# A change to a kernel

A Trainium2 kernel in raw Bass for eight cores. Each change is traced through the code before it is run; then its result is given, and at the end why.

## The inputs

From the reference program:

~~~python
D_MODEL = 1024
BATCH = 32
SEQ = 2048
DEPTH = 1
DEC_BATCH = 32
DEC_SEQ = 64
PAST_LEN = 4096
CHUNK = 64
N_HEADS = 8
HEAD_DIM = 64
ATT_DIM = N_HEADS * HEAD_DIM
BAND_CHUNKS = 8
BAND_PAST = BAND_CHUNKS * CHUNK
MAX_REL = 128
CONV_DIM = 512
CONV_W = 3
D_FF = -(-8 * D_MODEL // (3 * 256)) * 256
IN_DIM = 3 * CONV_DIM + 3 * ATT_DIM + 2 * D_MODEL
RMS_EPS = 1e-6
NEG_INF = -1e30
def setup_inputs(seed: int = 0) -> dict:
    key = jax.random.key(seed)
    ks = jax.random.split(key, 20)
    kv_rows = min(BAND_PAST, PAST_LEN)
    n = jax.random.normal
    f32 = jnp.float32
    return {
        "x_prompt": n(ks[0], (BATCH, SEQ, D_MODEL), f32),
        "x_sample": n(ks[1], (DEC_BATCH, DEC_SEQ, D_MODEL), f32),
        "state_conv": n(ks[2], (DEPTH, DEC_BATCH, CONV_W - 1, CONV_DIM), f32),
        "cache_k": n(ks[3], (DEPTH, DEC_BATCH, kv_rows, N_HEADS, HEAD_DIM), f32),
        "cache_v": n(ks[4], (DEPTH, DEC_BATCH, kv_rows, N_HEADS, HEAD_DIM), f32),
        "g_mix": 1.0 + 0.1 * n(ks[5], (DEPTH, D_MODEL), f32),
        "w_in": n(ks[6], (DEPTH, D_MODEL, IN_DIM), f32) * D_MODEL ** -0.5,
        "w_conv": n(ks[7], (DEPTH, CONV_W, CONV_DIM), f32) * CONV_W ** -0.5,
        "w_conv_out": n(ks[8], (DEPTH, CONV_DIM, D_MODEL), f32) * CONV_DIM ** -0.5,
        "rel_bias": 0.5 * n(ks[9], (DEPTH, N_HEADS, 2 * MAX_REL + 1), f32),
        "w_attn_out": n(ks[10], (DEPTH, ATT_DIM, D_MODEL), f32) * ATT_DIM ** -0.5,
        "w_out": n(ks[11], (DEPTH, D_MODEL, D_MODEL), f32) * D_MODEL ** -0.5,
        "g_ffn": 1.0 + 0.1 * n(ks[12], (DEPTH, D_MODEL), f32),
        "w_ff1": n(ks[13], (DEPTH, D_MODEL, D_FF), f32) * D_MODEL ** -0.5,
        "w_ff3": n(ks[14], (DEPTH, D_MODEL, D_FF), f32) * D_MODEL ** -0.5,
        "w_ff2": n(ks[15], (DEPTH, D_FF, D_MODEL), f32) * D_FF ** -0.5,
        "g_final": 1.0 + 0.1 * n(ks[16], (D_MODEL,), f32),
    }
~~~

## The kernel

This version passes the check below. Parts that the changes do not touch are left out, as marked.

~~~python
import numpy as np
from contextlib import ExitStack
import concourse.bass as bass
import concourse.mybir as mybir
from concourse.bass_utils import run_bass_kernel_spmd
F32 = mybir.dt.float32
BF16 = mybir.dt.bfloat16
AF = mybir.ActivationFunctionType
ALU = mybir.AluOpType
NCORES = 8
D = 1024
DFF = 2816
NH = 8
CD = 512
AD = 512
IN_DIM = 5120
SEQ = 2048
PB = 4
SB = 4
SL = 64
KVR = 512
NS = 4
NSCR = 5
EPS = 1e-6
NEG = -1e30
NT = PB * 4 + 1
LAST = NT - 1
KG = [(0, 8), (8, 8), (16, 6)]
RING = (0, 1, 2)
PAIRS = ((3, 4), (5, 6))
OBANK = 7
FIRST_HALVES = 4
LAST_HALVES = 2
class Tile2:
    def __init__(self, h, width, base=0):
        self.h = h
        self.width = width
        self.base = base
    def ap(self, off, dims, p0=0, pn=128):
        return bass.AP(self.h, p0 * self.width + self.base + off, [[self.width, pn]] + [list(d) for d in dims])
# ... lines 41 to 60 left out
def unit_uses():
    out = [(0, "q"), (0, "k")]
    for t in range(NT):
        for name, *_ in unit_table():
            ahead = name in ("q", "k")
            if not ahead or t + 1 < NT:
                out.append((t + ahead, name))
    return out
def kept_in(ui):
    return (2, 1, 0, 1, 2)[ui % 5]
def is_prompt(t):
    return t < LAST
def stores_kv(t):
    return t == LAST or t % 4 == 3
def subs(t):
    return 4 if t < LAST else 2
def cols(t):
    return 128 * subs(t)
def heads(t):
    return 8 * subs(t)
def first_block(t, i):
    return max(0, 4 - (t % 4) * 4 - i // 8) if is_prompt(t) else 0
def dense_table():
    out = [("conv", 0, 0)]
    for c in range(4):
        out += [("conv", c, 1), ("conv", c + 1, 0) if c < 3 else ("g", 0), ("conv", c, 2)]
    return out + [("g", m) for m in range(1, 16)]
DENSE = dense_table()
HALVES = 2 * len(DENSE) + 8
def halves_by(t, i, part):
    n = heads(t) + 3
    if i < 0:
        return FIRST_HALVES
    return FIRST_HALVES + (HALVES - FIRST_HALVES - LAST_HALVES) * (2 * i + part + 1) // (2 * n)
def dense_between(x0, x1):
    return [DENSE[x // 2] for x in range(x0, min(x1, 2 * len(DENSE))) if x % 2]
def co_between(x0, x1):
    return [x - 2 * len(DENSE) for x in range(max(x0, 2 * len(DENSE)), x1)]
def plan_groups():
    order, bank, before = {}, {}, {}
    holder = [None] * 8
    at = [0]
    count = [0]
    def book(key, banks):
        bank[key] = banks[0]
        before[key] = [holder[b] for b in banks if holder[b] is not None]
        for b in banks:
            holder[b] = key
    def end(key):
        count[0] += 1
        order[key] = count[0]
    def whole(key, ring=range(8)):
        at[0] = (at[0] + 1) % len(ring)
        book(key, (ring[at[0]],))
        end(key)
    def dense(t, x0, x1):
        for x in range(x0, x1):
            if x >= 2 * len(DENSE):
                whole(("co", t, x - 2 * len(DENSE)), RING)
                continue
            kind, *rest = DENSE[x // 2]
            key = (kind, t, *rest)
            if x % 2 == 0:
                at[0] = (at[0] + 1) % 3
                book(key, (RING[at[0]],))
            else:
                end(key)
    def keys(t, part):
        for m in part:
            whole(("k", t, m))
    for sub in range(4):
        whole(("t1", 0, sub))
    for m in range(4):
        whole(("q", 0, m))
    keys(0, range(4))
    for sub in range(4):
        whole(("v", 0, sub))
    for t in range(NT):
        n, ahead = heads(t), t + 1 < NT
        dense(t, 0, FIRST_HALVES)
        for i in range(n + 3):
            if i < n:
                book(("s", t, i), PAIRS[i % 2])
                end(("s", t, i))
            dense(t, halves_by(t, i - 1, 1), halves_by(t, i, 0))
# ... lines 146 to 155 left out
            if i >= 10 and (i - 10) % 8 == 0:
                whole(("ot", t, (i - 10) // 8), RING)
        dense(t, HALVES - LAST_HALVES, HALVES)
        if ahead:
            for sub in range(subs(t + 1)):
                whole(("t1", t + 1, sub))
        for m in range(8):
            whole(("ao", t, m))
        if ahead:
            for m in range(4):
                whole(("q", t + 1, m))
        for sub in range(subs(t)):
            for hf in range(2):
                whole(("wo", t, sub, hf))
            if sub >= 2:
                whole(("t2", t, sub - 2))
        if ahead:
            keys(t + 1, (0, 1))
        whole(("t2", t, subs(t) - 2))
        if ahead:
            keys(t + 1, (2,))
        whole(("t2", t, subs(t) - 1))
        if ahead:
            keys(t + 1, (3,))
            if stores_kv(t + 1):
                for sub in range(subs(t + 1)):
                    whole(("ks", t + 1, sub))
        for i in range(11):
            for jj in range(4):
                whole(("f", t, i, jj))
        for hf in range(2):
            for sub in range(subs(t)):
                book(("f2", t, hf, sub), (hf * 4 + sub,))
                end(("f2", t, hf, sub))
        if ahead:
            for sub in range(subs(t + 1)):
                whole(("v", t + 1, sub))
    return order, bank, before
def plan_scratch():
    slot, before, nth = {}, {}, {}
    holder = [None] * NSCR
    count = [0] * NSCR
    def book(key):
        s = len(slot) % NSCR
        slot[key] = s
        before[key] = holder[s]
        holder[s] = key
        if key[0] in ("ks", "vs"):
            count[s] += 1
            nth[key] = count[s]
    for t in range(NT):
        ahead = t + 1 < NT and stores_kv(t + 1)
        for c in range(4):
            book(("cc", t, c))
# ... lines 210 to 212 left out
        if ahead:
            for sub in range(subs(t + 1)):
                book(("ks", t + 1, sub))
        for c in range(22):
            book(("silu", t, c))
# ... lines 218 to 221 left out
def build_program():
    nc = bass.Bass("TRN2", target_bir_lowering=False)
    def din(name, shape):
        return nc.dram_tensor(name, shape, F32, kind="ExternalInput")
    def dout(name, shape):
        return nc.dram_tensor(name, shape, F32, kind="ExternalOutput")
# ... lines 228 to 247 left out
    ks = dout("ks", [SB, KVR, AD])
    vs = dout("vs", [SB, KVR, AD])
    units = unit_table()
    NU = len(units)
    unit_no = {u[0]: i for i, u in enumerate(units)}
    wsc = nc.dram_tensor("wsc", [NU, 128, 4096], BF16, kind="Internal")
# ... lines 254 to 263 left out
    order, bank, bank_before = plan_groups()
    slot, slot_before, slot_nth = plan_scratch()
    with ExitStack() as es:
        def sbt(name, shape, dtp):
            width = int(np.prod(shape[1:]))
            return Tile2(es.enter_context(nc.sbuf_tensor(name, shape, dtp)), width)
        xbuf = [sbt(f"xbuf{i}", [128, 4, 1024], F32) for i in range(2)]
        xcache = Tile2(xbuf[1].h.bitcast(BF16), 8192)
        xn = [sbt(f"xn{i}", [128, 1024], BF16) for i in range(4)]
        xnT = sbt("xnT", [128, 8, 512], BF16)
        xnT2 = sbt("xnT2", [128, 8, 512], BF16)
        qT = sbt("qT", [128, 4, 512], BF16)
# ... lines 276 to 283 left out
        arena_h = es.enter_context(nc.sbuf_tensor("arena", [128, 8192], F32))
        arena = Tile2(arena_h, 8192)
        arena_bf = Tile2(arena_h.bitcast(BF16), 16384)
        near = sbt("near", [128, NH, 256], F32)
        far = sbt("far", [128, NH], F32)
        cut = sbt("cut", [1, 192], BF16)
        P = [sbt(f"P{i}", [128, 640], BF16) for i in range(2)]
        PT = [sbt(f"PT{i}", [128, 640], BF16) for i in range(2)]
# ... lines 292 to 298 left out
        gfin = sbt("gfin", [128, 1024], F32)
        ident = sbt("ident", [128, 128], BF16)
        gmixc = sbt("gmixc", [128, 8], F32)
        gffnc = sbt("gffnc", [128, 8], F32)
        wcT = sbt("wcT", [128, 3, 4], F32)
        mhalf = sbt("mhalf", [128, 1], F32)
        stats = [[sbt(f"st{n}_{s}", [128, 4], F32) for s in range(4)] for n in range(3)]
        ps_h = es.enter_context(nc.psum_tensor("ps", [128, 4096], F32))
        psf = [Tile2(ps_h, 4096, 512 * i) for i in range(8)]
        psb = [Tile2(ps_h.bitcast(BF16), 8192, 1024 * i) for i in range(8)]
        def sem(name):
            return es.enter_context(nc.semaphore(name))
        group_done = sem("group_done")
        f2_done = sem("f2_done")
        init_done = sem("init_done")
        ident_done = sem("ident_done")
        sq_done, eps_done, rstd_done = sem("sq_done"), sem("eps_done"), sem("rstd_done")
        xn_done, xnT_done = sem("xn_done"), sem("xnT_done")
        q_done, k_done, ks_done, v_done, vs_done = sem("q_done"), sem("k_done"), sem("ks_done"), sem("v_done"), sem("vs_done")
        cc_done, u_done, tap_done, z_done = sem("cc_done"), sem("u_done"), sem("tap_done"), sem("z_done")
        prefix_done = sem("prefix_done")
        vmix_done = sem("vmix_done")
        gate_done = sem("gate_done")
        max_done, p_done = sem("max_done"), sem("p_done")
        near_done, bias_done = sem("near_done"), sem("bias_done")
        pt_dve_done, pt_act_done = sem("pt_dve_done"), sem("pt_act_done")
        rsum_done, o_done, oT_done = sem("rsum_done"), sem("o_done"), sem("oT_done")
        ma_done, mb_done, merged_done = sem("ma_done"), sem("mb_done"), sem("merged_done")
        x1_done, silu_done, h_done, x2_done, y_done = sem("x1_done"), sem("silu_done"), sem("h_done"), sem("x2_done"), sem("y_done")
        keep_sem = [sem(f"wkeep{i}") for i in range(NS)]
        w_sem = [sem(f"wload{i}") for i in range(NS)]
        cast_sem = [sem(f"wcast{i}") for i in range(NS)]
        x_sem = [sem(f"xload{i}") for i in range(8)]
        g_sem, gfin_sem, taps_sem = [sem("gmix"), sem("gffn")], sem("gfin"), sem("taps")
        near_sem, far_sem = sem("bias_near"), sem("bias_far")
        su_sem = [sem(f"sample_u{c}") for c in range(4)]
        cache_sem = [sem(f"cache{i}") for i in range(2)]
        kv_sem = [sem(f"kvstore{i}") for i in range(NSCR)]
        cs_sem = sem("convstore")
        pk_sem = [sem("ksthrough"), sem("vsthrough")]
        y_sem = [sem(f"ystore{i}") for i in range(8)]
        norm_number, xn_number = {}, {}
        for sub in range(4):
# ... lines 342 to 348 left out
        def xn_no(kind, t, sub):
            return xn_number[kind, t, sub]
        def kv_no(t, sub):
            return 4 * ([x for x in range(NT) if stores_kv(x)].index(t)) + sub + 1
        def unit_count(t, i):
            return 32 * t + i + 1
        def two_back(t, i):
            if i >= 2:
                return t, i - 2
            return (t - 1, heads(t - 1) + i - 2) if t else None
        def wait_group(e, kind, key):
            e.wait_ge(group_done, order[(kind,) + tuple(key)])
        def wait_transposed(e, t, i):
            e.wait_ge(pt_act_done if i % 2 else pt_dve_done, 16 * t + i // 2 + 1)
        def wait_evicted(e, key):
            kind, t = key[0], key[1]
            if kind == "t1":
                e.wait_ge(xnT_done, xn_no(0, t, key[2]))
            elif kind == "t2":
                e.wait_ge(xnT_done, xn_no(1, t, key[2]))
            elif kind == "q":
                e.wait_ge(q_done, 4 * t + key[2] + 1)
            elif kind == "k":
                e.wait_ge(k_done, 4 * t + key[2] + 1)
            elif kind == "ks":
                e.wait_ge(ks_done, kv_no(t, key[2]))
            elif kind == "v":
                if stores_kv(t):
                    e.wait_ge(vs_done, kv_no(t, key[2]))
                else:
                    e.wait_ge(v_done, 4 * t + key[2] + 1)
            elif kind == "conv":
                e.wait_ge([cc_done, u_done, z_done][key[3]], 4 * t + key[2] + 1)
            elif kind == "g":
                e.wait_ge(gate_done, 16 * t + key[2] + 1)
            elif kind == "s":
                e.wait_ge(p_done, unit_count(t, key[2]))
            elif kind == "pt":
                wait_transposed(e, t, key[2])
            elif kind == "pv":
                e.wait_ge(o_done, 4 * t + key[2] + 1)
            elif kind == "ot":
# ... lines 391 to 402 left out
        def wait_bank(e, key):
            for old in bank_before[key]:
                wait_evicted(e, old)
        def wait_scratch(e, key):
            old = slot_before[key]
            if old is None:
                return
            kind, t = old[0], old[1]
            if kind in ("ks", "vs"):
                e.wait_ge(kv_sem[slot[old]], 16 * slot_nth[old])
            elif kind == "cc":
                e.wait_ge(u_done, 4 * t + old[2] + 1)
            elif kind == "acc":
                e.wait_ge(z_done, 4 * t + old[2] + 1)
            elif kind == "mb":
                e.wait_ge(merged_done, 8 * t + old[2] + 1)
            elif kind == "silu":
                e.wait_ge(h_done, 22 * t + old[2] + 1)
        def w_ap(t, name, kc, c0, n):
            return wring[use_no[t, name] % NS].ap(kc * units[unit_no[name]][2] + c0, [[1, n]])
        def wait_weights(e, t, name):
            wait_unit_loaded(e, use_no[t, name])
        def wait_unit_loaded(e, n):
            cast, k = arrival[n]
            e.wait_ge(cast_sem[n % NS] if cast else w_sem[n % NS], 16 * k)
        def wait_slot(e, n):
            if n >= NS:
                wait_unit_used(e, n - NS)
                if n - NS in keeping:
                    e.wait_ge(keep_sem[n % NS], 16 * keeping[n - NS])
        def unit_end(t, name):
            if name == "q":
                return ("q", t, 3)
            if name == "k":
                return ("ks", t, subs(t) - 1) if stores_kv(t) else ("k", t, 3)
            if name == "v":
                return ("v", t, subs(t) - 1)
# ... lines 440 to 449 left out
            return ("f2part", t, int(name[3]), int(name[5]))
        def wait_unit_used(e, n):
            end = unit_end(*uses[n])
            if end[0] != "f2part":
                e.wait_ge(group_done, order[end])
            elif end[3] == 2:
                wait_group(e, "f2", (end[1], end[2], subs(end[1]) - 1))
            else:
                e.wait_ge(f2_done, 2 * (2 * end[1] + end[2]) + end[3] + 1)
        def cur_buf(t):
            return t % 2
        def key_tile(t, cur):
            if not is_prompt(t):
                return kTs, 256
            return kT[cur_buf(t) if cur else 1 - cur_buf(t)], 512
        def cache_keys(pair, odd):
            return Tile2(kT[odd].h, 2048) if pair == 0 else Tile2(xcache.h, 8192, 2048 * odd)
        def cache_values(pair, odd):
            return Tile2(va[odd].h, 2048) if pair == 0 else Tile2(xcache.h, 8192, 4096 + 2048 * odd)
        allow = nc.allow_non_contiguous_dma(reason="small one-time / strided loads")
        allow.__enter__()
        def sync_program(e):
            load_x(e, 0)
            e.dma_start(out=gmixc.ap(0, [[1, 8]]), in_=bass.AP(g_mix, 0, [[8, 128], [1, 8]])).then_inc(g_sem[0], 16)
            e.dma_start(out=wcT.ap(0, [[1, 12]]), in_=bass.AP(w_conv, 0, [[12, 128], [1, 12]])).then_inc(taps_sem, 16)
            e.dma_start(out=near.ap(0, [[1, 2048]]), in_=bass.AP(bias_near, 0, [[2048, 128], [1, 2048]])).then_inc(near_sem, 16)
            e.dma_start(out=far.ap(0, [[1, 8]]), in_=bass.AP(bias_far, 0, [[8, 128], [1, 8]])).then_inc(far_sem, 16)
            e.dma_start(out=gffnc.ap(0, [[1, 8]]), in_=bass.AP(g_ffn, 0, [[8, 128], [1, 8]])).then_inc(g_sem[1], 16)
            e.dma_start(out=gfin.ap(0, [[1, 1024]]), in_=bass.AP(g_fin, 0, [[0, 128], [1, 1024]])).then_inc(gfin_sem, 16)
            for n, (t, name) in enumerate(uses):
                if name == "g1" and t + 1 < NT:
# ... lines 481 to 487 left out
        def load_prefixes(e):
            e.wait_ge(z_done, 4 * LAST)
            e.wait_ge(cs_sem, 16 * 16)
            for c in range(4):
                e.dma_start(out=ubuf[c].ap(0, [[66, SB], [1, 2]]),
                            in_=bass.AP(sconv, c * 1024, [[8, 128], [2, SB], [1, 2]])).then_inc(su_sem[c], 16)
        def load_x(e, t):
            p = t % 2
            for sub in range(subs(t)):
                if t >= 2:
                    e.wait_ge(y_sem[4 * p + sub], 16 * ((t - 2) // 2 + 1))
                if is_prompt(t):
                    src = bass.AP(xp, ((t // 4) * SEQ + (t % 4) * 512 + sub * 128) * D, [[D, 128], [1, D]])
                else:
                    src = bass.AP(xs, sub * 128 * D, [[D, 128], [1, D]])
                e.dma_start(out=xbuf[p].ap(sub * 1024, [[1, 1024]]), in_=src).then_inc(x_sem[4 * p + sub], 16)
        def unit_place(n):
            ui = unit_no[uses[n][1]]
            return ui, units[ui][1] * units[ui][2]
        def keep_weights(e, n):
            ui, sz = unit_place(n)
            wait_unit_loaded(e, n)
            e.dma_start(out=bass.AP(wsc, ui * 128 * 4096, [[4096, 128], [1, sz]]),
                        in_=wring[n % NS].ap(0, [[1, sz]])).then_inc(keep_sem[n % NS], 16)
        def load_weights(e, n):
            ui, sz = unit_place(n)
            wait_slot(e, n)
            e.wait_ge(keep_sem[kept_at[ui] % NS], 16 * keeping[kept_at[ui]])
            e.dma_start(out=wring[n % NS].ap(0, [[1, sz]]),
                        in_=bass.AP(wsc, ui * 128 * 4096, [[4096, 128], [1, sz]])).then_inc(w_sem[n % NS], 16)
        def pool_rstd(e, kind, t):
            for sub in range(subs(t)):
                st, k = stats[kind][sub], norm_number[kind, t, sub]
                e.wait_ge(sq_done, k)
                e.tensor_scalar(out=st.ap(1, [[1, 1]]), in0=st.ap(0, [[1, 1]]), scalar1=EPS, scalar2=None,
                                op0=ALU.add).then_inc(eps_done, 1)
                e.wait_ge(eps_done, k)
                e.tensor_tensor(out=st.ap(2, [[1, 1]]), in0=st.ap(1, [[1, 1]]), in1=mhalf.ap(0, [[1, 1]]),
                                op=ALU.pow).then_inc(rstd_done, 1)
        def pool_cast(e, n0, n1):
            for n in range(n0, n1):
                if not arrival[n][0]:
                    continue
                ui, sz = unit_place(n)
                wait_slot(e, n)
                e.dma_start(out=wring[n % NS].ap(0, [[1, sz]]),
                            in_=bass.AP(wu, ui * 128 * 4096, [[4096, 128], [1, sz]])).then_inc(cast_sem[n % NS], 16)
        def pool_cache(e, pair):
            e.dma_start(out=vmix.ap(pair * 512, [[1, 512]], p0=0, pn=64),
                        in_=bass.AP(cv, ((2 * pair + 1) * KVR + KVR - SL) * AD, [[AD, 64], [1, AD]])).then_inc(cache_sem[pair], 16)
            for odd in range(2):
                src = (2 * pair + odd) * 128 * 2048
                e.dma_start(out=cache_keys(pair, odd).ap(0, [[1, 2048]]),
                            in_=bass.AP(ckT, src, [[2048, 128], [1, 2048]])).then_inc(cache_sem[pair], 16)
                e.dma_start(out=cache_values(pair, odd).ap(0, [[1, 2048]]),
                            in_=bass.AP(cvr, src, [[2048, 128], [1, 2048]])).then_inc(cache_sem[pair], 16)
# ... lines 544 to 609 left out
        def pe_transposes(e, kind, t, sub):
            key = (("t1", "t2")[kind], t, sub)
            b = bank[key]
            e.wait_ge(xn_done, xn_no(kind, t, sub))
            wait_bank(e, key)
            for kc in range(8):
                ins = e.transpose(out=psb[b].ap(kc * 128, [[1, 128]]), in_=xn[sub].ap(kc * 128, [[1, 128]]),
                                  identity=ident.ap(0, [[1, 128]]))
            ins.then_inc(group_done, 1)
        def pe_feature_group(e, key, t, name, c0, rhs, nk):
            b = bank[key]
            wait_bank(e, key)
            for kc in range(nk):
                ins = e.matmul(psf[b].ap(0, [[1, cols(t)]]), lhsT=w_ap(t, name, kc, c0, 128),
                               rhs=rhs.ap(kc * 512, [[1, cols(t)]]), start=(kc == 0), stop=(kc == nk - 1))
            ins.then_inc(group_done, 1)
        def pe_token_group(e, key, t, name, sub, lhs):
            b = bank[key]
            wait_bank(e, key)
            for kc in range(8):
                ins = e.matmul(psf[b].ap(0, [[1, 512]]), lhsT=lhs.ap(kc * 512 + sub * 128, [[1, 128]]),
                               rhs=w_ap(t, name, kc, 0, 512), start=(kc == 0), stop=(kc == 7))
            ins.then_inc(group_done, 1)
        def pe_dense(e, t, x0, x1):
            for x in range(x0, x1):
# ... lines 635 to 651 left out
                if x % 2:
                    ins.then_inc(group_done, 1)
        def pe_cut(e, out):
            e.matmul(out, lhsT=cut.ap(0, [[1, 128]], pn=1), rhs=cut.ap(128, [[1, 64]], pn=1), start=False, stop=True,
                     skip_group_check=True)
        def pe_scores(e, t, i):
# ... lines 658 to 664 left out
            if is_prompt(t):
# ... lines 666 to 672 left out
                e.matmul(psf[b + 1].ap(0, [[1, n]]), lhsT=q, rhs=own.ap(hc * stride, [[1, n]], p0=hp, pn=64),
                         start=True, stop=True).then_inc(group_done, 1)
            else:
                q_even = qT.ap(hc * 512 + sub * 128, [[1, 64]], p0=hp, pn=64)
# ... lines 677 to 682 left out
                e.matmul(psf[b].ap(64, [[1, 448]], p0=64, pn=64), lhsT=q_odd,
                         rhs=odd.ap(hc * 512, [[1, 448]], p0=hp, pn=64), start=True, stop=True)
                e.matmul(psf[b + 1].ap(0, [[1, 128]], p0=0, pn=64), lhsT=q_even,
                         rhs=own.ap(hc * stride + 128 * sub, [[1, 128]], p0=hp, pn=64), start=True, stop=True)
                e.matmul(psf[b + 1].ap(0, [[1, 64]], p0=64, pn=64), lhsT=q_odd,
                         rhs=odd.ap(hc * 512 + 448, [[1, 64]], p0=hp, pn=64), start=True, stop=True)
                e.matmul(psf[b + 1].ap(64, [[1, 64]], p0=64, pn=64), lhsT=q_odd,
                         rhs=own.ap(hc * stride + 128 * sub + 64, [[1, 64]], p0=hp, pn=64),
                         start=True, stop=True).then_inc(group_done, 1)
        def pe_transpose_p(e, t, i):
            key = ("pt", t, i)
            e.wait_ge(p_done, unit_count(t, i))
            for j in range(first_block(t, i), 5):
                ins = e.transpose(out=psb[bank[key]].ap(j * 128, [[1, 128]]), in_=P[i % 2].ap(j * 128, [[1, 128]]),
                                  identity=ident.ap(0, [[1, 128]]))
            ins.then_inc(group_done, 1)
        def pe_values(e, t, i):
            sub, h = i // 8, i % 8
# ... lines 701 to 704 left out
            if is_prompt(t):
                for j in range(first_block(t, i), 5):
                    v = va[cur_buf(t)] if j >= 4 - sub else va[1 - cur_buf(t)]
                    ins = e.matmul(psf[OBANK].ap(h * 64, [[1, 64]]), lhsT=pt.ap(j * 128, [[1, 128]]),
                                   rhs=v.ap((sub + j) % 4 * 512 + h * 64, [[1, 64]]),
                                   start=(j == first_block(t, i)), stop=(j == 4), skip_group_check=True)
            else:
                even, odd = cache_values(sub, 0), cache_values(sub, 1)
                for j in range(5):
                    v = even.ap(j * 512 + h * 64, [[1, 64]]) if j < 4 else vas.ap(sub * 512 + h * 64, [[1, 64]])
                    e.matmul(psf[OBANK].ap(h * 64, [[1, 64]], p0=0, pn=64), lhsT=pt.ap(j * 128, [[1, 64]]), rhs=v,
                             start=(j == 0), stop=(j == 4), skip_group_check=True)
                out = psf[OBANK].ap(h * 64, [[1, 64]], p0=64, pn=64)
                for j in range(5):
                    v = odd.ap(j * 512 + h * 64, [[1, 64]]) if j < 4 else vmix.ap(sub * 512 + h * 64, [[1, 64]])
                    ins = e.matmul(out, lhsT=pt.ap(j * 128 + 64, [[1, 64]]), rhs=v, start=(j == 0), stop=(j == 4),
                                   skip_group_check=True)
            ins.then_inc(group_done, 1)
        def pe_out_transposes(e, t, sub):
            key = ("ot", t, sub)
            e.wait_ge(o_done, 4 * t + sub + 1)
            wait_bank(e, key)
            for hc in range(4):
                ins = e.transpose(out=psb[bank[key]].ap(hc * 128, [[1, 128]]), in_=osb[sub % 2].ap(hc * 128, [[1, 128]]),
                                  identity=ident.ap(0, [[1, 128]]))
            ins.then_inc(group_done, 1)
        def pe_keys(e, t, part):
            for m in part:
                pe_feature_group(e, ("k", t, m), t, "k", m * 128, xnT, 8)
        def tensor_program(e):
            e.wait_ge(ident_done, 1)
            e.wait_ge(init_done, 6)
            for sub in range(4):
                pe_transposes(e, 0, 0, sub)
            e.wait_ge(xnT_done, xn_no(0, 0, 3))
            wait_weights(e, 0, "q")
            for m in range(4):
                pe_feature_group(e, ("q", 0, m), 0, "q", m * 128, xnT, 8)
            wait_weights(e, 0, "k")
            pe_keys(e, 0, range(4))
            wait_weights(e, 0, "v")
            for sub in range(4):
                pe_token_group(e, ("v", 0, sub), 0, "v", sub, xnT)
            for t in range(NT):
                n, ahead = heads(t), t + 1 < NT
                pe_dense(e, t, 0, FIRST_HALVES)
                e.wait_ge(q_done, 4 * t + 4)
                e.wait_ge(k_done, 4 * t + 4)
                for i in range(n + 3):
                    if i < n:
# ... lines 755 to 761 left out
                    if i == 2:
                        e.wait_ge(v_done, 4 * t + subs(t))
                        if not is_prompt(t):
                            e.wait_ge(vmix_done, 2)
# ... lines 766 to 775 left out
                for m in range(8):
                    pe_feature_group(e, ("ao", t, m), t, "ao", m * 128, oT, 4)
                if ahead:
                    wait_weights(e, t + 1, "q")
                    e.wait_ge(xnT_done, xn_no(0, t + 1, subs(t + 1) - 1))
                    for m in range(4):
                        pe_feature_group(e, ("q", t + 1, m), t + 1, "q", m * 128, xnT, 8)
                wait_weights(e, t, "wo0")
                wait_weights(e, t, "wo1")
                e.wait_ge(merged_done, 8 * t + 8)
                for sub in range(subs(t)):
                    for hf in range(2):
                        pe_token_group(e, ("wo", t, sub, hf), t, f"wo{hf}", sub, merged)
                    if sub >= 2:
                        pe_transposes(e, 1, t, sub - 2)
                if ahead:
                    wait_weights(e, t + 1, "k")
                    pe_keys(e, t + 1, (0, 1))
                pe_transposes(e, 1, t, subs(t) - 2)
                if ahead:
                    pe_keys(e, t + 1, (2,))
                pe_transposes(e, 1, t, subs(t) - 1)
                if ahead:
                    pe_keys(e, t + 1, (3,))
                    if stores_kv(t + 1):
                        for sub in range(subs(t + 1)):
                            pe_token_group(e, ("ks", t + 1, sub), t + 1, "k", sub, xnT)
                e.wait_ge(xnT_done, xn_no(1, t, subs(t) - 1))
                for i in range(11):
                    wait_weights(e, t, f"ff{i}")
                    for jj in range(4):
                        pe_feature_group(e, ("f", t, i, jj), t, f"ff{i}", jj * 128, xnT2, 8)
                e.wait_ge(h_done, 22 * t + 22)
                for hf in range(2):
                    for kg, (k0, nk) in enumerate(KG):
                        wait_weights(e, t, f"w2_{hf}_{kg}")
                        for sub in range(subs(t)):
                            key = ("f2", t, hf, sub)
                            if kg == 0:
                                wait_bank(e, key)
                            for kc in range(nk):
                                ins = e.matmul(psf[bank[key]].ap(0, [[1, 512]]),
                                               lhsT=arena_bf.ap((k0 + kc) * 512 + sub * 128, [[1, 128]]),
                                               rhs=w_ap(t, f"w2_{hf}_{kg}", kc, 0, 512),
                                               start=(kg == 0 and kc == 0), stop=(kg == 2 and kc == nk - 1))
                            if kg == 2:
                                ins.then_inc(group_done, 1)
                        if kg < 2:
                            ins.then_inc(f2_done, 1)
                if ahead:
                    wait_weights(e, t + 1, "v")
                    for sub in range(subs(t + 1)):
                        pe_token_group(e, ("v", t + 1, sub), t + 1, "v", sub, xnT)
        def act_square(e, kind, t, sub):
            if kind == 1 and t + 1 < NT and sub < subs(t + 1):
                wait_group(e, "t1", (t + 1, sub))
            elif kind == 0 and t > 1:
                wait_group(e, "t2", (t - 2, sub))
            e.activation(out=xn[sub].ap(0, [[1, 1024]]), in_=xbuf[t % 2].ap(sub * 1024, [[1, 1024]]), func=AF.Square,
                         scale=1.0 / 32, accum_out=stats[kind][sub].ap(0, [[1, 1]])).then_inc(sq_done, 1)
        def act_scale(e, kind, t, sub):
            e.wait_ge(rstd_done, norm_number[kind, t, sub])
            e.activation(out=xn[sub].ap(0, [[1, 1024]]), in_=xbuf[t % 2].ap(sub * 1024, [[1, 1024]]), func=AF.Copy,
                         scale=stats[kind][sub].ap(2, [[1, 1]])).then_inc(xn_done, 1)
        def act_evictions(e, t, x0, x1):
            for kind, *rest in dense_between(x0, x1):
                if kind == "conv" and rest[1] == 0:
# ... lines 843 to 845 left out
                    wait_group(e, "conv", (t, c, 0))
                    e.activation(out=scr[slot[key]].ap(0, [[1, cols(t)]]),
                                 in_=psf[bank["conv", t, c, 0]].ap(0, [[1, cols(t)]]), func=AF.Copy).then_inc(cc_done, 1)
                if kind == "g":
                    m = rest[0]
                    wait_group(e, "g", (t, m))
                    e.activation(out=arena.ap(m * 512, [[1, cols(t)]]), in_=psf[bank["g", t, m]].ap(0, [[1, cols(t)]]),
                                 func=AF.Tanh, scale=0.5).then_inc(gate_done, 1)
        def act_exp(e, t, i):
# ... lines 855 to 866 left out
        def act_transposed(e, t, i):
            n0 = 128 * first_block(t, i)
            if two_back(t, i):
                wait_group(e, "pvh", two_back(t, i))
            wait_group(e, "pt", (t, i))
            e.activation(out=PT[i % 2].ap(n0, [[1, 640 - n0]]), in_=psb[bank["pt", t, i]].ap(n0, [[1, 640 - n0]]),
                         func=AF.Copy).then_inc(pt_act_done, 1)
        def act_out(e, t, sub):
            wait_group(e, "ot", (t, sub))
            e.activation(out=oT.ap(sub * 128, [[512, 4], [1, 128]]),
                         in_=psb[bank["ot", t, sub]].ap(0, [[128, 4], [1, 128]]), func=AF.Copy).then_inc(oT_done, 1)
        def act_queries(e, t):
            for m in range(4):
                wait_group(e, "q", (t, m))
                e.activation(out=qT.ap(m * 512, [[1, cols(t)]]), in_=psf[bank["q", t, m]].ap(0, [[1, cols(t)]]),
                             func=AF.Copy, scale=0.125).then_inc(q_done, 1)
        def store_kv(e, t, sub, key, dst_p, dst_s):
            i, n = slot[key], slot_nth[key]
            if n > 1:
                e.wait_ge(kv_sem[i], 16 * (n - 1))
            if is_prompt(t):
                e.dma_start(out=bass.AP(dst_p, ((t // 4) * KVR + sub * 128) * AD, [[AD, 128], [1, AD]]),
                            in_=scr[i].ap(0, [[1, 512]])).then_inc(kv_sem[i], 16)
            else:
                e.dma_start(out=bass.AP(dst_s, (2 * sub * KVR + KVR - SL) * AD, [[KVR * AD, 2], [AD, 64], [1, AD]]),
                            in_=scr[i].ap(0, [[1, 512]])).then_inc(kv_sem[i], 16)
        def act_norm_ahead(e, t, i):
            S = subs(t + 1)
# ... lines 895 to 905 left out
        def scalar_program(e):
# ... lines 907 to 912 left out
            for t in range(NT):
                ahead = t + 1 < NT
                if 2 <= t < 2 + 2 * SB:
                    s = (t - 2) // 2
                    dst, src, done = ((ks, ck, pk_sem[0]), (vs, cv, pk_sem[1]))[t % 2]
                    if s:
                        e.wait_ge(done, 16 * s)
# ... lines 920 to 922 left out
                act_evictions(e, t, 0, FIRST_HALVES)
                if stores_kv(t):
                    for sub in range(subs(t)):
                        e.wait_ge(vs_done, kv_no(t, sub))
                        store_kv(e, t, sub, ("vs", t, sub), vp, vs)
                for i in range(n + 3):
# ... lines 929 to 935 left out
                    if ahead:
                        act_norm_ahead(e, t, i)
                act_evictions(e, t, halves_by(t, n + 2, 0), HALVES)
                act_out(e, t, subs(t) - 1)
                if ahead:
                    act_queries(e, t + 1)
                for sub in range(subs(t)):
                    e.wait_ge(x1_done, 8 * t + 2 * sub + 2)
                    act_square(e, 1, t, sub)
                    act_scale(e, 1, t, sub)
                if ahead and stores_kv(t + 1):
                    for sub in range(subs(t + 1)):
                        key = ("ks", t + 1, sub)
                        wait_scratch(e, key)
                        wait_group(e, "ks", (t + 1, sub))
                        e.activation(out=scr[slot[key]].ap(0, [[1, 512]]), in_=psf[bank[key]].ap(0, [[1, 512]]),
                                     func=AF.Copy).then_inc(ks_done, 1)
                    for sub in range(subs(t + 1)):
                        e.wait_ge(ks_done, kv_no(t + 1, sub))
                        store_kv(e, t + 1, sub, ("ks", t + 1, sub), kp, ks)
                for i in range(11):
                    for cc in range(2):
                        key = ("silu", t, 2 * i + cc)
                        wait_scratch(e, key)
                        wait_group(e, "f", (t, i, cc))
                        e.activation(out=scr[slot[key]].ap(0, [[1, cols(t)]]),
                                     in_=psf[bank["f", t, i, cc]].ap(0, [[1, cols(t)]]), func=AF.Silu).then_inc(silu_done, 1)
                for sub in range(subs(t)):
                    e.wait_ge(x2_done, 8 * t + subs(t) + sub + 1)
                    act_square(e, 2, t, sub)
        def dve_xnT(e, kind, t, sub):
            key = (("t1", "t2")[kind], t, sub)
            g = gffnc if kind else gmixc
            e.wait_ge(group_done, order[key])
            e.tensor_tensor(out=(xnT2 if kind else xnT).ap(sub * 128, [[512, 8], [1, 128]]), in0=psb[bank[key]].ap(0, [[128, 8], [1, 128]]),
                            in1=g.ap(0, [[1, 8], [0, 128]]), op=ALU.mult).then_inc(xnT_done, 1)
        def dve_max(e, t, i):
# ... lines 973 to 983 left out
            e.tensor_reduce(out=negmax[i % 2].ap(0, [[1, 1]]), in_=psf[bank["s", t, i]].ap(s0 + 128 * j0, [[1, 640 - 128 * j0]]),
                            axis=mybir.AxisListType.X, op=ALU.max, negate=True).then_inc(max_done, 1)
        def dve_transposed(e, t, i):
            n0 = 128 * first_block(t, i)
            if two_back(t, i):
                wait_group(e, "pvh", two_back(t, i))
            wait_group(e, "pt", (t, i))
            e.tensor_copy(out=PT[i % 2].ap(n0, [[1, 640 - n0]]),
                          in_=psb[bank["pt", t, i]].ap(n0, [[1, 640 - n0]])).then_inc(pt_dve_done, 1)
        def dve_normalize(e, t, sub):
            e.wait_ge(p_done, unit_count(t, 8 * sub + 7))
            if 4 * t + sub >= 1:
                e.wait_ge(o_done, 4 * t + sub)
            e.reciprocal(out=rsum.ap(0, [[1, 8]]), in_=sums[sub % 2].ap(0, [[1, 8]])).then_inc(rsum_done, 1)
            if 4 * t + sub >= 2:
                wait_group(e, "ot", (t, sub - 2) if sub >= 2 else (t - 1, sub + 2))
            wait_group(e, "pv", (t, sub))
            e.wait_ge(rsum_done, 4 * t + sub + 1)
            e.tensor_tensor(out=osb[sub % 2].ap(0, [[64, 8], [1, 64]]), in0=psf[OBANK].ap(0, [[64, 8], [1, 64]]),
                            in1=rsum.ap(0, [[1, 8], [0, 64]]), op=ALU.mult).then_inc(o_done, 1)
        def dve_conv_step(e, t, c, step):
# ... lines 1005 to 1036 left out
            else:
                e.wait_ge(tap_done, 3 * k)
                wait_group(e, "conv", (t, c, 2))
                e.tensor_tensor(out=zT.ap(c * 512, [[1, cols(t)]]), in0=psf[bank["conv", t, c, 2]].ap(0, [[1, cols(t)]]),
                                in1=sa.ap(0, [[1, cols(t)]]), op=ALU.mult).then_inc(z_done, 1)
        def dve_conv(e, t, at, x, most):
            done = dense_between(0, x)
            while most and at < 20 and ("conv", at // 5, 2 if at % 5 == 4 else 1) in done:
                dve_conv_step(e, t, at // 5, at % 5)
                at, most = at + 1, most - 1
            return at
        def dve_gate_a(e, t, x0, x1):
            for m in co_between(x0, x1):
                a = arena.ap(m * 512, [[1, cols(t)]])
                e.wait_ge(gate_done, 16 * t + 16)
                wait_group(e, "co", (t, m))
                e.scalar_tensor_tensor(out=a, in0=a, scalar=1.0, in1=psf[bank["co", t, m]].ap(0, [[1, cols(t)]]),
                                       op0=ALU.add, op1=ALU.mult).then_inc(ma_done, 1)
        def dve_keys(e, t, part):
            own, stride = key_tile(t, True)
            for m in part:
                wait_group(e, "k", (t, m))
                e.tensor_copy(out=own.ap(m * stride, [[1, cols(t)]]),
                              in_=psf[bank["k", t, m]].ap(0, [[1, cols(t)]])).then_inc(k_done, 1)
        def dve_values(e, t, sub):
            v = va[cur_buf(t)] if is_prompt(t) else vas
            b = bank["v", t, sub]
            wait_group(e, "v", (t, sub))
            if not is_prompt(t):
                e.tensor_copy(out=vmix.ap(sub * 512, [[1, 512]], p0=64, pn=64),
                              in_=psf[b].ap(0, [[1, 512]], p0=64, pn=64)).then_inc(vmix_done, 1)
            e.tensor_copy(out=v.ap(sub * 512, [[1, 512]]), in_=psf[b].ap(0, [[1, 512]])).then_inc(v_done, 1)
            if stores_kv(t):
                key = ("vs", t, sub)
                wait_scratch(e, key)
                e.tensor_copy(out=scr[slot[key]].ap(0, [[1, 512]]), in_=psf[b].ap(0, [[1, 512]])).then_inc(vs_done, 1)
        def dve_final(e, t, sub):
            x = xbuf[t % 2].ap(sub * 1024, [[1, 1024]])
            e.wait_ge(rstd_done, norm_number[2, t, sub])
            e.scalar_tensor_tensor(out=x, in0=x, scalar=stats[2][sub].ap(2, [[1, 1]]),
                                   in1=gfin.ap(0, [[1, 1024]]), op0=ALU.mult, op1=ALU.mult).then_inc(y_done, 1)
        def vector_program(e):
            e.wait_ge(init_done, 2)
            e.tensor_copy(out=ident.ap(0, [[1, 128]]), in_=scr[0].ap(0, [[1, 128]])).then_inc(ident_done, 1)
            e.wait_ge(g_sem[0], 16)
            for sub in range(4):
# ... lines 1083 to 1091 left out
            e.wait_ge(near_done, 8)
            dve_keys(e, 0, range(4))
            for sub in range(4):
                dve_values(e, 0, sub)
            for t in range(NT):
# ... lines 1097 to 1113 left out
                for m in range(8):
# ... lines 1115 to 1117 left out
                    wait_group(e, "ao", (t, m))
                    e.scalar_tensor_tensor(out=sb.ap(0, [[1, cols(t)]]), in0=arena.ap(4096 + m * 512, [[1, cols(t)]]), scalar=1.0,
                                           in1=psf[bank["ao", t, m]].ap(0, [[1, cols(t)]]),
                                           op0=ALU.add, op1=ALU.mult).then_inc(mb_done, 1)
                    e.wait_ge(ma_done, 8 * t + m + 1)
                    e.wait_ge(mb_done, 8 * t + m + 1)
                    e.tensor_tensor(out=merged.ap(m * 512, [[1, cols(t)]]), in0=arena.ap(m * 512, [[1, cols(t)]]),
                                    in1=sb.ap(0, [[1, cols(t)]]), op=ALU.add).then_inc(merged_done, 1)
                for sub in range(subs(t)):
                    for hf in range(2):
                        x = xbuf[t % 2].ap(sub * 1024 + hf * 512, [[1, 512]])
                        wait_group(e, "wo", (t, sub, hf))
                        e.scalar_tensor_tensor(out=x, in0=psf[bank["wo", t, sub, hf]].ap(0, [[1, 512]]), scalar=0.5, in1=x,
                                               op0=ALU.mult, op1=ALU.add).then_inc(x1_done, 1)
                    if sub >= 2:
                        dve_xnT(e, 1, t, sub - 2)
                if ahead:
                    dve_keys(e, t + 1, (0, 1))
                dve_xnT(e, 1, t, subs(t) - 2)
                if ahead:
                    dve_keys(e, t + 1, (2,))
                dve_xnT(e, 1, t, subs(t) - 1)
                if ahead:
                    dve_keys(e, t + 1, (3,))
                for i in range(11):
                    for cc in range(2):
                        c = 2 * i + cc
                        key = ("f", t, i, 2 + cc)
                        e.wait_ge(silu_done, 22 * t + c + 1)
                        e.wait_ge(group_done, order[key])
                        e.tensor_tensor(out=arena_bf.ap(c * 512, [[1, cols(t)]]), in0=psf[bank[key]].ap(0, [[1, cols(t)]]),
                                        in1=scr[slot["silu", t, c]].ap(0, [[1, cols(t)]]), op=ALU.mult).then_inc(h_done, 1)
                for hf in range(2):
                    for sub in range(subs(t)):
                        x = xbuf[t % 2].ap(sub * 1024 + hf * 512, [[1, 512]])
                        wait_group(e, "f2", (t, hf, sub))
                        e.tensor_tensor(out=x, in0=psf[bank["f2", t, hf, sub]].ap(0, [[1, 512]]), in1=x,
                                        op=ALU.add).then_inc(x2_done, 1)
                if ahead:
# ... lines 1157 to 1163 left out
            def _(e):
                sync_program(e)
            @block.gpsimd
            def _(e):
                pool_program(e)
            @block.scalar
            def _(e):
                scalar_program(e)
            @block.vector
            def _(e):
                vector_program(e)
            @block.tensor
            def _(e):
                tensor_program(e)
        allow.__exit__(None, None, None)
    return nc
_NC_CACHE = {}
# ... lines 1181 to 1232 left out
~~~

## The check

Each version is built for the chip and then run in the instruction-level simulator with its race detector on. The run must end, and the outputs must be finite and agree with the reference within bounds. A version can fail by a data race, a semaphore race, a deadlock, NaN or inf, wrong values, a read of memory that it has not written, or a refusal by the build. The simulator fills memory that was never written with NaN and refuses most reads of bytes that still belong to an earlier tile. The race detector takes semaphore waits and drains, with what follows from them, as order. Queue order serves between TensorE's matmuls and transposes, except in the row-tile case below; on another engine it does not order a compute instruction's write after an earlier compute instruction's read, whatever the distance. It also counts as data races, when nothing orders them, two engines on one PSUM bank and 32-partition quadrant, reads included; two matmuls from different row tiles of one tiling mode into one bank and quadrant; and two Pool instructions in which different Q7 cores both read or both write the same 16 partitions, the cores being counted from each operand's start partition. A wait on an engine's compute instruction covers its earlier compute instructions. Most reads of SBUF or PSUM bytes last written under another tensor's name are refused, padding included.

## Change 1, to the kernel above

~~~diff
--- before.py
+++ after.py
@@ -96,6 +96,10 @@
     return [DENSE[x // 2] for x in range(x0, min(x1, 2 * len(DENSE))) if x % 2]
 def co_between(x0, x1):
     return [x - 2 * len(DENSE) for x in range(max(x0, 2 * len(DENSE)), x1)]
+def key_parts(t):
+    if subs(t) == 2:
+        return (0,), (1,), ()
+    return (0, 1), (2,), (3,)
 def plan_groups():
     order, bank, before = {}, {}, {}
     holder = [None] * 8
@@ -127,7 +131,7 @@
                 end(key)
     def keys(t, part):
         for m in part:
-            whole(("k", t, m))
+            whole(("ks" if stores_kv(t) else "k", t, m))
     for sub in range(4):
         whole(("t1", 0, sub))
     for m in range(4):
@@ -170,16 +174,16 @@
             if sub >= 2:
                 whole(("t2", t, sub - 2))
         if ahead:
-            keys(t + 1, (0, 1))
+            keys(t + 1, key_parts(t + 1)[0])
         whole(("t2", t, subs(t) - 2))
         if ahead:
-            keys(t + 1, (2,))
+            keys(t + 1, key_parts(t + 1)[1])
         whole(("t2", t, subs(t) - 1))
         if ahead:
-            keys(t + 1, (3,))
+            keys(t + 1, key_parts(t + 1)[2])
             if stores_kv(t + 1):
-                for sub in range(subs(t + 1)):
-                    whole(("ks", t + 1, sub))
+                for m in range(4):
+                    whole(("k", t + 1, m))
         for i in range(11):
             for jj in range(4):
                 whole(("f", t, i, jj))
@@ -314,7 +318,7 @@
         ident_done = sem("ident_done")
         sq_done, eps_done, rstd_done = sem("sq_done"), sem("eps_done"), sem("rstd_done")
         xn_done, xnT_done = sem("xn_done"), sem("xnT_done")
-        q_done, k_done, ks_done, v_done, vs_done = sem("q_done"), sem("k_done"), sem("ks_done"), sem("v_done"), sem("vs_done")
+        q_done, k_done, ks_done, kb_done, v_done, vs_done = sem("q_done"), sem("k_done"), sem("ks_done"), sem("kb_done"), sem("v_done"), sem("vs_done")
         cc_done, u_done, tap_done, z_done = sem("cc_done"), sem("u_done"), sem("tap_done"), sem("z_done")
         prefix_done = sem("prefix_done")
         vmix_done = sem("vmix_done")
@@ -462,6 +466,8 @@
             if not is_prompt(t):
                 return kTs, 256
             return kT[cur_buf(t) if cur else 1 - cur_buf(t)], 512
+        def key_rows(sub, c0, n):
+            return arena_bf.ap(22 * 512 + sub * 512 + c0, [[1, n]])
         def cache_keys(pair, odd):
             return Tile2(kT[odd].h, 2048) if pair == 0 else Tile2(xcache.h, 8192, 2048 * odd)
         def cache_values(pair, odd):
@@ -730,7 +736,19 @@
             ins.then_inc(group_done, 1)
         def pe_keys(e, t, part):
             for m in part:
-                pe_feature_group(e, ("k", t, m), t, "k", m * 128, xnT, 8)
+                if stores_kv(t):
+                    pe_token_group(e, ("ks", t, m), t, "k", m, xnT)
+                else:
+                    pe_feature_group(e, ("k", t, m), t, "k", m * 128, xnT, 8)
+        def pe_key_transposes(e, t):
+            e.wait_ge(kb_done, kv_no(t, subs(t) - 1))
+            for m in range(4):
+                key = ("k", t, m)
+                wait_bank(e, key)
+                for sub in range(subs(t)):
+                    ins = e.transpose(out=psb[bank[key]].ap(sub * 128, [[1, 128]]), in_=key_rows(sub, m * 128, 128),
+                                      identity=ident.ap(0, [[1, 128]]))
+                ins.then_inc(group_done, 1)
         def tensor_program(e):
             e.wait_ge(ident_done, 1)
             e.wait_ge(init_done, 6)
@@ -790,16 +808,15 @@
                         pe_transposes(e, 1, t, sub - 2)
                 if ahead:
                     wait_weights(e, t + 1, "k")
-                    pe_keys(e, t + 1, (0, 1))
+                    pe_keys(e, t + 1, key_parts(t + 1)[0])
                 pe_transposes(e, 1, t, subs(t) - 2)
                 if ahead:
-                    pe_keys(e, t + 1, (2,))
+                    pe_keys(e, t + 1, key_parts(t + 1)[1])
                 pe_transposes(e, 1, t, subs(t) - 1)
                 if ahead:
-                    pe_keys(e, t + 1, (3,))
+                    pe_keys(e, t + 1, key_parts(t + 1)[2])
                     if stores_kv(t + 1):
-                        for sub in range(subs(t + 1)):
-                            pe_token_group(e, ("ks", t + 1, sub), t + 1, "k", sub, xnT)
+                        pe_key_transposes(e, t + 1)
                 e.wait_ge(xnT_done, xn_no(1, t, subs(t) - 1))
                 for i in range(11):
                     wait_weights(e, t, f"ff{i}")
@@ -948,6 +965,7 @@
                         key = ("ks", t + 1, sub)
                         wait_scratch(e, key)
                         wait_group(e, "ks", (t + 1, sub))
+                        e.wait_ge(kb_done, kv_no(t + 1, sub))
                         e.activation(out=scr[slot[key]].ap(0, [[1, 512]]), in_=psf[bank[key]].ap(0, [[1, 512]]),
                                      func=AF.Copy).then_inc(ks_done, 1)
                     for sub in range(subs(t + 1)):
@@ -1052,7 +1070,20 @@
                 wait_group(e, "co", (t, m))
                 e.scalar_tensor_tensor(out=a, in0=a, scalar=1.0, in1=psf[bank["co", t, m]].ap(0, [[1, cols(t)]]),
                                        op0=ALU.add, op1=ALU.mult).then_inc(ma_done, 1)
+        def dve_key_rows(e, t, part):
+            for sub in part:
+                wait_group(e, "ks", (t, sub))
+                e.tensor_copy(out=key_rows(sub, 0, 512), in_=psf[bank["ks", t, sub]].ap(0, [[1, 512]])).then_inc(kb_done, 1)
+        def dve_keys_turned(e, t):
+            own, stride = key_tile(t, True)
+            for m in range(4):
+                wait_group(e, "k", (t, m))
+                e.tensor_copy(out=own.ap(m * stride, [[1, cols(t)]]),
+                              in_=psb[bank["k", t, m]].ap(0, [[1, cols(t)]])).then_inc(k_done, 1)
         def dve_keys(e, t, part):
+            if stores_kv(t):
+                dve_key_rows(e, t, part)
+                return
             own, stride = key_tile(t, True)
             for m in part:
                 wait_group(e, "k", (t, m))
@@ -1132,13 +1163,15 @@
                     if sub >= 2:
                         dve_xnT(e, 1, t, sub - 2)
                 if ahead:
-                    dve_keys(e, t + 1, (0, 1))
+                    dve_keys(e, t + 1, key_parts(t + 1)[0])
                 dve_xnT(e, 1, t, subs(t) - 2)
                 if ahead:
-                    dve_keys(e, t + 1, (2,))
+                    dve_keys(e, t + 1, key_parts(t + 1)[1])
                 dve_xnT(e, 1, t, subs(t) - 1)
                 if ahead:
-                    dve_keys(e, t + 1, (3,))
+                    dve_keys(e, t + 1, key_parts(t + 1)[2])
+                    if stores_kv(t + 1):
+                        dve_keys_turned(e, t + 1)
                 for i in range(11):
                     for cc in range(2):
                         c = 2 * i + cc
~~~

### Trace

1. The diff in order.
 - `key_parts(t)`: the split of the key groups, (0,),(1,),() for 2 subs, otherwise (0,1),(2,),(3,).
 - `plan_groups`: on storing tiles the early groups become "ks" and the four late ones become "k".
 - `kb_done`: a new semaphore.
 - `key_rows`: a view of `arena_bf` at 11264 + 512·sub.
 - `pe_keys`: token groups on storing tiles. `pe_key_transposes`: new.
 - `tensor_program`: uses the new split and the transposes.
 - `scalar_program`: adds a `kb_done` wait before the ks copy.
 - `dve_key_rows`, `dve_keys_turned`, the branch in `dve_keys`, and their places in `vector_program`.

2. Which tiles change? `stores_kv` holds for t = 3, 7, 11, 15, 16. Tile 0 does not store, so the prologue calls `keys(0, range(4))`, `pe_keys` and `dve_keys` keep the old path. Tile 16 has subs 2, so its parts give ks 0 and 1. The others have subs 4 and get ks 0 to 3. Every token group is therefore computed once.

3. Semaphore values. `kb_done` rises once per sub by DVE alone. `kv_no` gives 1..4 for t=3, 5..8 for t=7, 13..16 for t=15, and 17, 18 for t=16, which equals the running count. `k_done` still gets four increments per tile: tile 3 brings 13..16 through `dve_keys_turned`, and tile 16 brings 65..68. `wait_evicted` for "k", `4 * t + key[2] + 1`, fits. `ks_done` is still incremented by ACT per sub.

4. Plan against queue order at t=2 (next tile 3). Plan: wo(3,1), t2(1), ks0, ks1, t2(2), ks2, t2(3), ks3, k0..k3, f. PE issues wo, t2(sub−2), parts 0, t2(2), part 1, t2(3), part 2, then `pe_key_transposes` for m 0..3, which is the same order. At t=15: ks0, t2(2), ks1, t2(3), nothing, k0..k3. The loop `for m in range(4)` is used in both places, so the order numbers match the `group_done` increments: one per token group, and one per m after the sub loop.

5. Could the banks deadlock? Call ks0 position p. Then k0 is p+6, k1 p+7, k2 p+8, k3 p+9. With eight banks in rotation, k2 waits for ks0 and k3 for ks1, that is, for `ks_done` from ACT. ACT reaches the ks copies after `act_square(1)`/`act_scale` of all four subs; these need `x1_done` (DVE, finished before `dve_keys`), `rstd_done` (GpSimd, in `pool_rstd`, after ACT's `sq_done`) and the t1 groups, which are earlier on PE. ACT then needs scratch, group ks and `kb_done`. The slots' earlier holders appear to be tile t's mb, released by `merged_done`; part of that booking is left out, but its order is not altered by the change. `kb_done` comes from DVE, which needs only ks0 to get there. No edge leads back to k2.
 f(0,0) follows t2(2), f(0,1) follows ks2, f(0,3) follows ks3, and f(1,0) follows k0 through `k_done`. DVE does the k copies before any f work, and those wait only for PE groups already issued. At t=15, k0..k3 are p+4..p+7, and f(0,0) waits for ks0. No cycle here either.

6. DVE order: wo pairs, xnT(t2 1), rows 0,1, xnT(t2 2), row 2, xnT(t2 3), row 3, turned. Each wait is for a group that PE issues before it needs anything from a later DVE item; `e.wait_ge(kb_done, kv_no(t, subs(t) - 1))` needs row 3, whose group ks3 is already on the queue. Order closes.

7. Do two engines share a ks bank? DVE reads it for the rows, and ACT reads it for scratch. ACT's added line `e.wait_ge(kb_done, kv_no(t + 1, sub))` puts its read after DVE's. The Trainium skill says that even two reads of one bank and quadrant by different engines collide, so that line is what matters. The next PE writer waits for `ks_done`, which follows ACT's read and, through `kb_done`, DVE's read.

8. Where do the rows lie? bf16 11264 + 4·512 ends at 13312 of 16384, in bounds. h fills c·512 for c 0..21, ending at 11264, so h and the f2 operand reads are disjoint. In fp32 columns the rows are 5632..6655: gates 11 and 12.
 Who still uses those? `in0=arena.ap(4096 + m * 512` with m = 3, 4 on DVE. DVE queue order does not settle a write after an earlier read, but `e.wait_ge(mb_done, 8 * t + m + 1)` runs after each, up to m=7, on the same queue. The reads are complete before the rows. ACT's Tanh writes of tile t are covered by `gate_done` 16t+16 in `dve_gate_a`.

9. The next write of those bytes: ACT Tanh for gates 11, 12 of tile t+1, after `wait_group(e, "g", (t, m))`. That PE group stands behind the transposes in PE's queue, and the semaphore wait covers earlier PE work. PE had itself waited for `kb_done`, so DVE's row writes are ordered too. Rows written again at t=15 follow the transposes done in t=14: DVE has waited for many later PE groups. The name is unchanged as well: `arena_bf` is a bitcast of the same tensor.

10. Values. ks rows are [token, feature], copied from fp32 to bf16. Transposing `key_rows(sub, m * 128, 128)` puts feature m·128+p on partition p and token sub·128+j at column sub·128+j. The copy to `own.ap(m * stride, cols)` is the former layout: stride 512, or 256 with cols 256 for tile 16. One rounding to bf16 happens as before, and the transpose is exact.

11. Legality. `psb` output, input and identity are all bf16; runs of 128 start at multiples of 128, so each pair fills one aligned word as the Trainium skill requires of 2-byte transposes. The widest column is 512 of 1024 in the bank. DVE writes bf16 only to SBUF. For an unwritten read: tile 16 reads rows 0 and 1 only, and both are written.

12. Weights and xnT. `unit_end` gives ("ks", t, subs−1) for "k" on storing tiles; this remains the last reader, since transposes use no weights. `wait_weights(e, t + 1, "k")` precedes part 0, and xnT was awaited before q. For `kT`, DVE's write of `kT[cur_buf(t+1)]` follows group k, behind tile t's scores on PE. Tile 16 writes `kTs`.

13. Left-out lines (`pool_program`, `pe_scores`, part of `wait_evicted`) may use `k_done` or the group numbers; both keep their meanings, and a `k_done` value still means the key tile is written. No unseen line is needed for a failure or shown to cause one.

14. Weighing: no fault was found. The riskiest access is the row write over gates 11 and 12, closed by the `mb_done` wait; next is the double reading of the ks bank, closed by ACT's `kb_done` wait. The forecast is a pass.

Verdict before the run: it passes the check (chance of passing: 90 in 100).

### Result

The version passed the check. It also gave the right result on a Trainium2 chip.

## Why change 1 passed

A near version failed with a data race:

~~~text
PsumBankConflict: PSUM bank conflict (core 0): Activation READ(ps) and the earlier DVE READ(ps) both use PSUM bank 3, partitions 0-31, and nothing orders them: the earlier instruction is DVE instruction #560 and engine Activation is only synchronized with DVE instructions through #558.
Prior Instruction I-9897 : DVE TensorCopy out=[dt.bfloat16@arena_set+11264:[[16384, 128], [1, 512]]] in=[dt.float32@ps_set+1536:[[4096, 128], [1, 512]]]  update:S[kb_done]++1
Current Instruction I-3829 : ACT Activation out=[dt.float32@scr2_set:[[512, 128], [1, 512]]] in=[dt.float32@ps_set+1536:[[4096, 128], [1, 512]], 0, 1, 0] func=ActivationFunctionType.Copy  update:S[ks_done]++1
~~~

From that version to this one:

~~~diff
--- before.py
+++ after.py
@@ -377,5 +377,4 @@
             elif kind == "ks":
                 e.wait_ge(ks_done, kv_no(t, key[2]))
-                e.wait_ge(kb_done, kv_no(t, key[2]))
             elif kind == "v":
                 if stores_kv(t):
@@ -967,4 +966,5 @@
                         wait_scratch(e, key)
                         wait_group(e, "ks", (t + 1, sub))
+                        e.wait_ge(kb_done, kv_no(t + 1, sub))
                         e.activation(out=scr[slot[key]].ap(0, [[1, 512]]), in_=psf[bank[key]].ap(0, [[1, 512]]),
                                      func=AF.Copy).then_inc(ks_done, 1)
~~~

The most fragile place is the "ks" bank, which now has two readers. DVE copies it into `key_rows` and ACT copies it into `scr`, and both became ready at `wait_group(e, "ks", (t + 1, sub))`. `e.wait_ge(kb_done, kv_no(t + 1, sub))` before ACT's copy puts ACT after DVE.

The near version waited for `kb_done` in `wait_evicted` and in `pe_key_transposes`, but not before ACT's copy. The wait in `wait_evicted` holds back the TensorE group that next takes the bank, not ACT. Its message names this pair: the DVE TensorCopy from `ps_set+1536` (bank 3) to `arena_set+11264`, which is row 0, with `update:S[kb_done]++1`, and the ACT Activation reading the same `ps_set+1536` with `update:S[ks_done]++1`. ACT was synchronized only through DVE #558, and the copy is #560.

The rule comes from the message, and a skill page agrees: two engines on one bank and quadrant collide even when both only read, with error 1004 and wrong data measured on trn2. Dropping the wait from `wait_evicted` is safe, because `ks_done` now follows `kb_done`. Before the change, ACT was the only reader of a "ks" bank.

The trace in hindsight. Step 7 decided it: it asked whether two engines share a ks bank and closed that with ACT's `kb_done` wait, the same line that separates the near version from this one. Step 14 ranked this risk second, behind the rows over gates 11 and 12; the recount agrees with step 8 (columns 5632 to 6655, `mb_done` waited for after every read).

Recounted: `kb_done` 17 and 18 for tile 16, `k_done` 13 to 16 for tile 3, and the bank distances p+6 to p+9. Step 5's "appear to be tile t's mb" rests on left-out booking lines, and step 13 names other unseen lines. The result settles the open doubts about deadlock, scratch slots and transpose layout.

To carry over. When a change gives a PSUM bank a second reader on another engine, check that a wait stands before one of the two reads themselves. A wait that only guards the bank's next writer leaves the readers unordered, and on trn2 even two reads of one bank and quadrant collide.
